# A change to a kernel

A Trainium2 kernel in Tile for eight cores. Each change is traced through the code before it is run; then its result is given, and at the end why.

## The inputs

From the reference program:

~~~python
D_MODEL = 1024
BATCH = 1
SEQ = 1024
DEPTH = 2
CTX_LEN = 256
GRID_W = 64
BLOCK = 128
WINDOW = 128
ROPE_BASE = 10000.0
EPS = 1e-6
NEG_INF = -1e30
H_A = 8
HKV_A = 2
G_A = H_A // HKV_A
HD_A = 64
SCALE_A = HD_A ** -0.5
H_B = 8
Q_LORA = 384
KV_LORA = 256
NOPE_B = 64
ROPE_B = 32
V_B = 64
SCALE_B = (NOPE_B + ROPE_B) ** -0.5
W_C = 512
CONV_K = 3
W_BRANCH = 512
IN_SIZES = (H_A * HD_A, HKV_A * HD_A, HKV_A * HD_A, W_BRANCH,
            Q_LORA, KV_LORA, ROPE_B, W_BRANCH,
            W_C, W_C, W_C, W_BRANCH,
            D_MODEL, D_MODEL, D_MODEL)
D_IN = sum(IN_SIZES)
kernel_name = "hybrid_gated_branch_diffusion_trunk"
_drawn_inputs = setup_float32
def setup_float32(seed: int = 0) -> dict:
    key = jax.random.key(0)
    ks = jax.random.split(key, 17)
    f32 = jnp.float32
    def nrm(k, shape, scale):
        return jax.random.normal(k, shape, f32) * scale
    return {
        "x": nrm(ks[0], (BATCH, SEQ, D_MODEL), 1.0),
        "c": nrm(ks[1], (BATCH, D_MODEL), 1.0),
        "ctx": nrm(ks[2], (BATCH, CTX_LEN, D_MODEL), 1.0),
        "c_ctx": nrm(ks[3], (D_MODEL,), 1.0),
        "w_mod": nrm(ks[4], (DEPTH, D_MODEL, 3 * D_MODEL), 0.5 * D_MODEL ** -0.5),
        "b_mod": nrm(ks[5], (DEPTH, 3 * D_MODEL), 0.01),
        "g_pre": 1.0 + nrm(ks[6], (DEPTH, D_MODEL), 0.05),
        "g_post": 1.0 + nrm(ks[7], (DEPTH, D_MODEL), 0.05),
        "w_in": nrm(ks[8], (DEPTH, D_MODEL, D_IN), D_MODEL ** -0.5),
        "sink": nrm(ks[9], (DEPTH, H_A), 1.0),
        "g_qa": 1.0 + nrm(ks[10], (DEPTH, Q_LORA), 0.05),
        "w_qb": nrm(ks[11], (DEPTH, Q_LORA, H_B * (NOPE_B + ROPE_B)), Q_LORA ** -0.5),
        "g_kva": 1.0 + nrm(ks[12], (DEPTH, KV_LORA), 0.05),
        "w_kvb": nrm(ks[13], (DEPTH, KV_LORA, H_B * (NOPE_B + V_B)), KV_LORA ** -0.5),
        "conv_w": nrm(ks[14], (DEPTH, CONV_K, W_C), CONV_K ** -0.5),
        "w_branch": nrm(ks[15], (DEPTH, 3, W_BRANCH, D_MODEL), W_BRANCH ** -0.5),
        "w_o": nrm(ks[16], (DEPTH, D_MODEL, D_MODEL), D_MODEL ** -0.5),
    }
def setup_float32(seed=0):
    import zlib
    import numpy as np
    out = dict(_drawn_inputs(seed))
    spreads = {}
    factors = {'b_mod': 3.01, 'g_post': 2.71, 'sink': 8.0, 'g_qa': 8.0, 'g_kva': 8.0}
    for name, (base, spread) in spreads.items():
        noise = np.random.default_rng([zlib.crc32(name.encode()), seed]).standard_normal(out[name].shape)
        drawn = base * np.exp(spread * noise) if base else spread * noise
        out[name] = jnp.asarray(drawn.astype(out[name].dtype))
    for name, factor in factors.items():
        out[name] = (out[name] * factor).astype(out[name].dtype)
    return out
def setup_inputs():
    return {k: jnp.asarray(v).astype(jnp.bfloat16) for k, v in setup_float32(0).items()}
~~~

## The kernel

This version passes the check below. Parts that the changes do not touch are left out, as marked.

~~~python
import numpy as np
import ml_dtypes
import concourse.bass as bass
from concourse import mybir
from concourse.kernels.custom_comms.mesh import tile_mesh_allgather_device, tile_mesh_alltoall_device
F16 = mybir.dt.float16
BF = mybir.dt.bfloat16
F32 = mybir.dt.float32
ALU = mybir.AluOpType
ACTF = mybir.ActivationFunctionType
AX = mybir.AxisListType.X
GROUPS = [list(range(8))]
EPS = 1e-6
TK = 160
# ... lines 15 to 27 left out
def _tables():
# ... lines 29 to 44 left out
    for r in range(8):
        t = slice(r * 128, (r + 1) * 128)
        tab[r, :, 0:128] = np.tile(ca[:, t], (4, 1))
        tab[r, :, 128:256] = np.tile(sa[:, t], (4, 1))
        C = np.concatenate([np.tile(cb[:, t], (2, 1)), np.ones((32, 32))], 1)
        S = np.concatenate([np.tile(sb[:, t], (2, 1)), np.zeros((32, 32))], 1)
        tq[:, r, :] = np.concatenate([np.ones((64, TK)), C, S], 0) * sc_b
        tab[r, 0:64, 256:416] = np.concatenate([C, S], 0)
# ... lines 53 to 77 left out
    E = np.concatenate([rot, rot2, rot, rot2], 0).T.copy()
    return tab, tq, msk.astype(ml_dtypes.bfloat16), perm.astype(np.float16), E
def kernel(tc, ins, outs):
    nc = tc.nc
    V, A, P, T = nc.vector, nc.scalar, nc.gpsimd, nc.tensor
# ... lines 83 to 101 left out
    with es:
        cp = es.enter_context(tc.tile_pool(name="const", bufs=1))
        wp = es.enter_context(tc.tile_pool(name="wring", bufs=NW))
        ap = es.enter_context(tc.tile_pool(name="act", bufs=1))
        sp = es.enter_context(tc.tile_pool(name="scr", bufs=2))
        pmm = es.enter_context(tc.tile_pool(name="pmm", bufs=3, space=bass.MemoryType.PSUM))
        pS = es.enter_context(tc.tile_pool(name="pS", bufs=3, space=bass.MemoryType.PSUM))
        pT = es.enter_context(tc.tile_pool(name="pT", bufs=1, space=bass.MemoryType.PSUM))
        pY = es.enter_context(tc.tile_pool(name="pY", bufs=1, space=bass.MemoryType.PSUM))
# ... lines 111 to 149 left out
        def after(inst, name):
# ... lines 151 to 153 left out
        def wload(l, c0, n=512, gate=None):
            win = ins["w_in"][l].rearrange("(k p) c -> p k c", p=128)
            t = wtile()
            for k in (0, 2, 4, 6):
                i = dma(t[:, k:k + 2, 0:n], win[:, k:k + 2, c0:c0 + n])
                if gate is not None and k == 0:
                    after(i, gate)
            return t
        def wload_lat(l, gate=None):
# ... lines 163 to 166 left out
            if gate is not None:
                after(i, gate)
# ... lines 169 to 182 left out
        def wload_rest(l, W, gate_at, gate):
# ... lines 184 to 202 left out
            for i in range(2):
# ... lines 204 to 206 left out
                W["o"].append(t)
# ... lines 208 to 220 left out
        pt = pT.tile([128, 512], BF, name="pt", tag="T")
        T.transpose(pt[:, 0:16], crow[:], idbf[0:16, 0:16])
        cT = pt[:, 0:16]
# ... lines 224 to 229 left out
        V.tensor_copy(out=sc4[:, 0:2, :], in_=sc[:].rearrange("p (c k) -> p c k", c=2))
# ... lines 231 to 256 left out
        for (src, n, off) in ((xin, 128, 0), (cin, 32, 128)):
            pt = pT.tile([128, 8, n], BF, name="pt", tag="T")
            for k in range(8):
                T.transpose(pt[:, k, :], src[:, k * 128:(k + 1) * 128], idbf[0:n, 0:n])
            V.tensor_copy(out=xT[:, :, off:off + n], in_=pt[:])
        pt = pT.tile([128, 512], BF, name="pt", tag="T")
        T.transpose(pt[:, 0:90], vrow[:], idbf[0:90, 0:90])
        T.transpose(pt[:, 128:152], wrow[:], idbf[0:24, 0:24])
        vec = cp.tile([128, 90], F32, name="vec")
        V.tensor_copy(out=vec[:], in_=pt[:, 0:90])
        cw = cp.tile([128, 2, 3, 4], F32, name="cw")
        V.tensor_copy(out=cw[:].rearrange("p a b c -> p (a b c)"), in_=pt[:, 128:152])
# ... lines 269 to 286 left out
        def warm(n):
            ps = mmt()
            for _ in range(n):
# ... lines 290 to 303 left out
        def parts(a, b):
            r = []
            if a < 128:
                r.append((0, a, min(b, 128)))
            if b > 128:
                r.append((1, max(a, 128), b))
# ... lines 310 to 342 left out
        def lat_norm(l, mine, st):
# ... lines 344 to 357 left out
            A.copy(mine[64:128, O_KR + a:O_KR + b], ps[64:128, 0:n])
# ... lines 359 to 364 left out
        def akv_x(l, W, h, mine):
# ... lines 366 to 373 left out
            A.copy(mine[:, O_VA:O_VA + 128], ps[:, 128:256])
# ... lines 375 to 379 left out
        def akv_c(l, W, h, mine):
# ... lines 381 to 386 left out
            A.copy(mine[:, O_KA + 128:O_KA + 160], ps[:, 0:32])
            A.copy(mine[:, O_VAC:O_VAC + 32], ps[:, 32:64])
# ... lines 389 to 396 left out
        units = []
        debt = [0.0]
        def fill(us):
            debt[0] += us
            while units and (debt[0] > 0.3 * units[0][0] or units[0][0] == 0.0):
                c, f = units.pop(0)
# ... lines 403 to 441 left out
        def layer(l, W, h, mine, Wn):
            last = l == 1
            N = 128 if last else TK
# ... lines 445 to 448 left out
            def proj_units(wts, n, rhs, evac, per, cost=None):
                us = []
                box = {}
                for i, (wt, c) in enumerate(wts):
                    def f(i=i, wt=wt, c=c):
                        o = i % per
                        if o == 0:
                            box["ps"] = mmt()
                        ps = box["ps"]
# ... lines 458 to 462 left out
                    us.append((8 * n / 1950.0, f))
                return us
            G = 2 if not last else 4
# ... lines 466 to 481 left out
            units.extend(proj_units([(W["qa"], i * 128) for i in range(4)], N, h, qa_evac, G))
# ... lines 483 to 493 left out
            units.extend(zu[:2])
            units.append((0.2, qa_rot))
            units.extend(zu[2:])
            units.extend(silu_units(W["za"], szA))
            units.extend(silu_units(W["zc"], szC))
# ... lines 499 to 501 left out
            units.extend(proj_units([(W["bc"], i * 128) for i in range(4)], N, h, bz_evac, G))
            if last:
                units[12:12] = state["late0"]
# ... lines 505 to 509 left out
            units.extend(gate_units(W["ga"], tga))
# ... lines 511 to 515 left out
            A.copy(kx[64:128], rx[64:128, :, O_KR:O_KR + 128])
# ... lines 517 to 521 left out
            def kproj(r0, rn):
# ... lines 523 to 527 left out
                A.copy(kx[0:64, r0:r0 + rn, :], pv[:, :, 0:128])
                V.tensor_copy(out=kc[0:64, r0:r0 + rn, :], in_=pv[:, :, 128:160])
            def qproj(r0, rn):
# ... lines 531 to 536 left out
                if not last:
                    V.tensor_tensor(qc[:, r0:r0 + rn, :], pv[:, :, 128:160], tq[:, r0:r0 + rn, 128:160], ALU.mult)
            def vproj(v):
# ... lines 540 to 544 left out
                A.copy(v[:, 0:8, :], ps[:].rearrange("p (t d) -> p t d", t=8))
# ... lines 546 to 551 left out
            if last:
# ... lines 553 to 574 left out
            if not last:
# ... lines 576 to 592 left out
            NC = 130 if last else 164
            zz = at([128, 4, 164], "zz")
            ccs = at([128, 4, 164], "ccs")
            def cc_evac(i0, g, pv):
                A.copy(ccs[:, i0:i0 + g, 0:NC], pv)
            def uc_evac(i0, g, pv):
                V.tensor_tensor(zz[:, i0:i0 + g, 0:NC], pv, ccs[:, i0:i0 + g, 0:NC], ALU.mult)
            units.extend(proj_units([(W["cc"], i * 128) for i in range(4)], NC, hC, cc_evac, 2))
            units.extend(proj_units([(W["uc"], i * 128) for i in range(4)], NC, hC, uc_evac, 2))
            yzA, yzB, yzC = at([128, 4, TK], "yzA"), at([128, 4, TK], "yzB"), at([128, 4, TK], "yzC")
            def conv(i):
                def f():
                    cv = sp.tile([128, 164], F32, name="cv", tag="cv")
                    c1 = cv[:, 1:NC - 1]
                    V.tensor_scalar(c1, zz[:, i, 0:NC - 2], cw[:, l, 0, i:i + 1], None, ALU.mult)
                    for t in (1, 2):
                        V.scalar_tensor_tensor(c1, zz[:, i, t:NC - 2 + t], cw[:, l, t, i:i + 1], c1, ALU.mult, ALU.add)
                    P.tensor_tensor(yzC[:, i, 0:128], cv[:, 1:129], bz[:, i, 0:128], ALU.mult)
                    if not last:
                        P.tensor_tensor(yzC[:, i, 128:160], cv[:, 131:163], bz[:, i, 128:160], ALU.mult)
                return f
            if not last:
                units.append((1.6, lambda: mod_part(1)))
            gcu = gate_units(W["gc"], tgc)
            for i in range(4):
                units.extend(gcu[2 * i:2 * i + 2])
                units.append((0.0, conv(i)))
            units.extend(gate_units(W["gb"], tgb))
            mbox = {}
            def get_macc():
                if "m" not in mbox:
                    mbox["m"] = sp.tile([128, 8, TK], F32, name="macc", tag="u", bufs=1)
                return mbox["m"]
            def merge_units(bi, yz, tg, first, n):
                us = []
                box = {}
                per = 2 if n > 128 else 4
                for dt in range(8):
                    def f(dt=dt):
                        o = dt % per
                        if o == 0:
                            box["ps"] = mmt()
                        ps = box["ps"]
# ... lines 636 to 638 left out
                        if o == per - 1:
                            c0 = dt - o
                            pv = ps[:, 0:per * n].rearrange("p (i t) -> p i t", i=per)
                            ma = get_macc()[:, c0:c0 + per, 0:n]
                            if first:
                                V.scalar_tensor_tensor(ma, tg[:, c0:c0 + per, 0:n], 1.0, pv, ALU.add, ALU.mult)
                            else:
                                tmp = sp.tile([128, 4, 128], F32, name="mb", tag="mb")
                                tv = tmp[:].rearrange("p a b -> p (a b)")[:, 0:per * n].rearrange("p (i t) -> p i t", i=per)
                                V.scalar_tensor_tensor(tv, tg[:, c0:c0 + per, 0:n], 1.0, pv, ALU.add, ALU.mult)
                                V.tensor_tensor(ma, ma, tv, ALU.add)
                    us.append((4 * n / 1950.0, f))
                return us
            if last:
                units.extend(state["late"])
            units.extend(merge_units(2, yzC, tgc, True, N))
            units.append((0.0, lambda: mbox.update(done=True)))
            slow = []
            if not last:
# ... lines 658 to 717 left out
                    P.tensor_tensor(cx["og"], cx["og"], rs[:].unsqueeze(1).broadcast_to([128, 8, 32]), ALU.mult)
                    P.tensor_tensor(xT[:, :, 128:160], xT[:, :, 128:160], cx["og"], ALU.add)
                    cx["sq"] = sp.tile([128, 8, 32], BF, name="sqc", tag="sqc")
                    P.tensor_tensor(cx["sq"][:], xT[:, :, 128:160], xT[:, :, 128:160], ALU.mult)
                def c_h():
                    rs = c_rs(o1024, 8, EPS)
                    t = c_tmp()
                    P.tensor_tensor(t, xT[:, :, 128:160], rs[:].unsqueeze(1).broadcast_to([128, 8, 32]), ALU.mult)
                    P.tensor_tensor(t, t, bc(av[:, 1, :, 1]), ALU.mult)
                    cx["h"] = sp.tile([128, 8, 32], F16, name="hnc", tag="m16c", bufs=1)
                    P.tensor_tensor(cx["h"][:], t, bc(modc[:, 1, 0:8, 1]), ALU.add)
                def c_lat():
                    hh, wkv = cx["h"], Wn["kv"]
                    ps = mmt()
                    for k in range(8):
                        for i in range(2):
                            T.matmul(ps[:, i * 32:(i + 1) * 32], lhsT=wkv[:, k, i * 128:(i + 1) * 128], rhs=hh[:, k, :],
                                     start=(k == 0 and i == 0), stop=(k == 7), skip_group_check=True)
                        T.matmul(ps[:, 128:160], lhsT=Wn["kr"][:, k, :], rhs=hh[:, k, :], start=False, stop=(k == 7),
                                 skip_group_check=True)
                        T.matmul(ps[:, 64:96], lhsT=wkv[:, k, 256:384], rhs=hh[:, k, :], start=False, stop=(k == 7),
                                 skip_group_check=True)
                        T.matmul(ps[:, 96:128], lhsT=wkv[:, k, 384:512], rhs=hh[:, k, :], start=False, stop=(k == 7),
                                 skip_group_check=True)
                    lc32 = c_tmp()
                    cx["l"] = lc32
                    A.copy(lc32[:, 0:5, :], ps[:, 0:160].rearrange("p (i t) -> p i t", i=5))
                    cx["sq"] = sp.tile([128, 8, 32], BF, name="sqc", tag="sqc")
                    P.tensor_tensor(cx["sq"][:, 0:2, :], lc32[:, 0:2, :], lc32[:, 0:2, :], ALU.mult)
                    cx["R"] = sp.tile([64, TK], F32, name="R", tag="R")
                    P.tensor_copy(out=cx["R"][0:32, 0:32], in_=lc32[0:32, 4, :])
                    P.memset(cx["R"][32:64, 0:32], 0.0)
                    P.tensor_copy(out=mn[:, O_KA + 128:O_KA + 160], in_=lc32[:, 2, :])
                    P.tensor_copy(out=mn[:, O_VAC:O_VAC + 32], in_=lc32[:, 3, :])
                def c_norm():
                    lc32 = cx["l"]
                    ps = mmt()
                    T.matmul(ps[:, 0:32], lhsT=Er[:], rhs=cx["R"][:, 0:32], start=True, stop=True)
                    A.copy(mn[64:128, O_KR + 128:O_KR + 160], ps[64:128, 0:32])
                    rs = c_rs(o256, 2, EPS)
                    for i in range(2):
                        P.tensor_scalar(lc32[:, i, :], lc32[:, i, :], gkva[:, 2 + i:3 + i], None, ALU.mult)
                        P.tensor_tensor(mn[:, O_LK + i * TK + 128:O_LK + i * TK + 160], lc32[:, i, :], rs[:], ALU.mult)
                slow = [c_init, c_merge(1, yzB, tgb), c_merge(0, yzA, tga), c_out(0), c_out(1)]
            nqt = 8 if last else 10
            lpB, nmB = at([128, 10, 3], "lpB", F32), at([128, 10, 3], "nmB", F32)
            lpA, nmA = at([128, 8, 3], "lpA", F32), at([128, 8, 3], "nmA", F32)
            V.memset(lpA[:], 1.0)
            V.tensor_copy(out=nmA[:, :, 2], in_=nsink[:, 8 * l:8 * l + 8])
            acc = {}
            ysend = at([64, 8, 128], "ysend")
            yR = at([64, 8, 128], "yR")
            ysc, yRc = at([64, 8, 32], "ysc"), at([64, 8, 32], "yRc")
            vctx = at([128, 2, 128], "vctx")
            yc_cc = None if last else Gather(yRc[:], ysc[:], "yc", rearrange="R p S t -> S p R t")
            def weights(E, key, nm3, l3, n):
                tag = key[0]
                nf = sp.tile([128, 4], F32, name="nf", tag="nf" + tag)[:, 0:n]
                g = sp.tile([128, 4, 3], F32, name="g", tag="g" + tag)
                gv = g[:, 0:n, :]
                lf = sp.tile([128, 4, 3], F32, name="lf", tag="lf" + tag)[:, 0:n, :]
                V.tensor_reduce(nf, nm3, axis=AX, op=ALU.min)
                V.tensor_tensor(gv, nf.unsqueeze(2).broadcast_to([128, n, 3]), nm3, ALU.subtract)
                A.activation(gv, gv, ACTF.Exp)
                E.tensor_tensor(lf, l3, gv, ALU.mult)
                if E is V:
                    V.tensor_reduce(nf, lf, axis=AX, op=ALU.add)
                else:
                    P.tensor_tensor(nf, lf[:, :, 0], lf[:, :, 1], ALU.add)
                    P.tensor_tensor(nf, nf, lf[:, :, 2], ALU.add)
                acc[key] = (g, nf, n)
            def norm_weights(E, key):
                g, nf, n = acc[key]
                gv = g[:, 0:n, :]
                V.reciprocal(nf, nf)
                E.tensor_tensor(gv, gv, nf.unsqueeze(2).broadcast_to([128, n, 3]), ALU.mult)
                return g
            def combine(E, out, y, g, n, C):
                yv = y[:, 0:n, 0:64 * C].rearrange("p t (c d) -> p t c d", c=C)
                E.tensor_tensor(yv, yv, g[:, 0:n, 0:C].unsqueeze(3).broadcast_to([128, n, C, 64]), ALU.mult)
# ... lines 798 to 806 stand in the diff
                        if t >= 8:
                            T.matmul(S[:, 0:256], lhsT=qcf[:, (t - 8) * 128:(t - 7) * 128], rhs=kcf, start=True, stop=True)
                            return S[:, 0:256]
                        q = qxf[:, t * 128:(t + 1) * 128]
                        if c < 2:
                            T.matmul(S[:], lhsT=q, rhs=kxf[:, c * 512:(c + 1) * 512], start=True, stop=True)
                            return S[:]
                        T.matmul(S[:, 0:256], lhsT=q, rhs=kcf, start=True, stop=True)
                        return S[:, 0:256]
                    def pv(prT):
                        if c == 0:
                            box["y"] = pY.tile([128, 192], F32, name="y", tag="Y")
                        y = box["y"]
                        k0, n = (4 * c, 4 if c < 2 else 2) if t < 8 else (8, 2)
                        for j in range(n):
                            T.matmul(y[:, c * 64:(c + 1) * 64], lhsT=prT[:, j * 128:(j + 1) * 128], rhs=vB[:, k0 + j, :],
                                     start=(j == 0), stop=(j == n - 1))
# ... lines 824 to 843 stand in the diff
                else:
# ... lines 845 to 861 stand in the diff
            def open_y():
                while not last and "mod1" not in state:
                    c, f = units.pop(0)
                    f()
                state["y"] = Gather(yR[:], ysend[:], "y", rearrange="R p S t -> S p R t")
            def vctx_make():
                pt = pT.tile([128, 2, 128], F16, name="pt", tag="T")
                for kt in range(2):
                    T.transpose(pt[:, kt, :], vcT[:, kt * 4:(kt + 1) * 4, :].rearrange("p r t -> p (r t)"), id16[:])
                V.tensor_copy(out=vctx[:], in_=pt[:])
            def a_job(hh):
                kv, j, b, box = hh // 4, hh // 2, (hh % 2) * 64, {}
                def c0():
                    S = smt()
                    T.matmul(S[:, 0:384], lhsT=qAr[b:b + 64, j, :], rhs=kd[b:b + 64, kv, 0:384], start=True,
                             stop=False, skip_group_check=True)
                    T.matmul(S[:, 0:128], lhsT=id16[:], rhs=msk[:, 0:128], start=False, stop=False, skip_group_check=True)
                    T.matmul(S[:, 256:384], lhsT=id16[:], rhs=msk[:, 128:256], start=False, stop=True, skip_group_check=True)
                    return S[:, 0:384]
                def c1():
                    S = smt()
                    T.matmul(S[:, 0:256], lhsT=qAr[b:b + 64, j, :], rhs=kd[b:b + 64, kv, 384:640], start=True, stop=True)
                    return S[:, 0:256]
                def mk(c):
                    def pv(prT):
                        if c == 0:
                            box["y"] = pY.tile([128, 192], F32, name="y", tag="Y")
                        y = box["y"]
                        src, n = (vwin, 3) if c == 0 else (vctx, 2)
                        for k in range(n):
                            T.matmul(y[:, c * 64:(c + 1) * 64], lhsT=prT[:, k * 128:(k + 1) * 128],
                                     rhs=src[:, k, kv * 64:(kv + 1) * 64], start=(k == 0), stop=(k == n - 1))
                        if c == 1:
                            grp = hh // 4
                            if ("A", grp) not in acc:
                                acc["A", grp] = sp.tile([128, 4, 128], F32, name="yA", tag="yA")
                            A.copy(acc["A", grp][:, hh % 4, :], y[:, 0:128])
                    return dict(S=(c0, c1)[c], nm=nmA[:, hh, c:c + 1], lp=lpA[:, hh, c:c + 1], n=3 - c, pv=pv, after=[])
                return [mk(0), mk(1)]
            def a_w(h0, n, E):
                hs = slice(h0, h0 + n)
                weights(E, ("A", "w", h0), nmA[:, hs, :], lpA[:, hs, :], n)
            def a_mul(h0, n, E):
                g = norm_weights(E, ("A", "w", h0))
                y16 = sp.tile([128, 4, 64], F16, name="yA16", tag="yA16")
                acc["yA16", h0] = y16
                combine(E, y16[:, 0:n, :], acc["A", h0 // 4][:, h0 % 4:h0 % 4 + n, :], g, n, 2)
            def a_put(h0, n):
                y16 = acc["yA16", h0]
                pt = pT.tile([128, 512], F16, name="pt", tag="T")
                for i in range(n // 2):
                    T.transpose(pt[:, i * 128:(i + 1) * 128], y16[:, 2 * i:2 * i + 2, :].rearrange("p a d -> p (a d)"), id16[:])
                V.tensor_tensor(yzA[:, h0 // 2:(h0 + n) // 2, 0:128], pt[:, 0:64 * n].rearrange("p (i t) -> p i t", i=n // 2),
                                szA[:, h0 // 2:(h0 + n) // 2, 0:128], ALU.mult)
            def ac_job(half):
                def c0():
                    S = smt()
                    for i in range(4):
                        hh = half * 4 + i
                        b = (hh % 2) * 64
                        T.matmul(S[i * 32:(i + 1) * 32, 0:256], lhsT=qA[b:b + 64, hh // 2, 128:160],
                                 rhs=kd[b:b + 64, half, 384:640], start=True, stop=True, tile_position=(b, i * 32))
                    return S[:, 0:256]
                def pv(prT):
                    y = pY.tile([128, 192], F32, name="y", tag="Y")[:, 0:64]
                    for i in range(4):
                        for kt in range(2):
                            T.matmul(y[i * 32:(i + 1) * 32, :], lhsT=prT[:, kt * 128 + i * 32:kt * 128 + (i + 1) * 32],
                                     rhs=vctx[:, kt, half * 64:half * 64 + 64], start=(kt == 0), stop=(kt == 1),
                                     tile_position=(0, i * 32))
                    if half == 0:
                        acc["yC"] = sp.tile([128, 2, 64], F32, name="yC", tag="sqc")
                    A.copy(acc["yC"][:, half, :], y)
                return [dict(S=c0, nm=nmC[:, half, 0:1], lp=lpC[:, half, 0:1], n=2, pv=pv, after=[])]
            def ac_w():
                weights(P, ("A", "c"), nmC[:], lpC[:], 2)
            def ac_mul():
                g = norm_weights(P, ("A", "c"))
                y16 = sp.tile([128, 4, 64], F16, name="yA16", tag="yA16")
                acc["yC16"] = y16
                P.tensor_tensor(y16[:, 0:2, :], acc["yC"][:], g[:, 0:2, 0:1].broadcast_to([128, 2, 64]), ALU.mult)
            def ac_put():
                pz = pY.tile([128, 192], F32, name="y", tag="Y")
                for half in range(2):
                    for i in range(4):
                        b = (i % 2) * 64
                        T.matmul(pz[b:b + 64, half * 64 + (i // 2) * 32:half * 64 + (i // 2) * 32 + 32],
                                 lhsT=acc["yC16"][:, half, :], rhs=id16[:, i * 32:(i + 1) * 32],
                                 start=True, stop=True, tile_position=(0, b))
                V.tensor_tensor(yzA[:, :, 128:160], pz[:, 0:128].rearrange("p (i t) -> p i t", i=4), szA[:, :, 128:160], ALU.mult)
            def yzb_make():
                yRo = at([128, 4, 128], "yRo", tag="ccs")
                V.tensor_tensor(yzB[0:64, :, 0:128], yR[:, 0::2, :], szB[0:64, :, 0:128], ALU.mult)
                V.tensor_copy(out=yRo[64:128], in_=yR[:, 1::2, :])
                V.tensor_tensor(yzB[64:128, :, 0:128], yRo[64:128], szB[64:128, :, 0:128], ALU.mult)
                units.extend(merge_units(1, yzB, tgb, False, 128))
            if not last:
                nmC, lpC = at([128, 2, 3], "nmC", F32), at([128, 2, 3], "lpC", F32)
                P.memset(lpC[:, :, 1:2], 1.0)
                P.memset(lpC[:, :, 2:3], 0.0)
                for i in range(4):
                    for half in range(2):
# ... lines 964 to 991 stand in the diff
                wsum[0] -= w
            def get(i):
                return seq[i] if 0 <= i < len(seq) else None
            for i in range(-3, len(seq) + 1):
                c2, c1, c0, cm = get(i + 3), get(i + 2), get(i), get(i - 1)
                if c2 is not None:
                    c2["ps"] = c2["S"]()
                if c1 is not None:
                    S = c1["ps"]
                    V.tensor_reduce(c1["nm"], S, axis=AX, op=ALU.max, negate=True)
                    c1["pr"] = sp.tile([128, 512], F16, name="pr", tag="pr", bufs=3)
                    A.activation(c1["pr"][:, 0:S.shape[-1]], S, ACTF.Exp, bias=c1["nm"], accum_out=c1["lp"])
                if c0 is not None:
                    n = c0["n"]
                    pt = pT.tile([128, 512], F16, name="pt", tag="T")
                    for k in range(n):
                        T.transpose(pt[:, k * 128:(k + 1) * 128], c0["pr"][:, k * 128:(k + 1) * 128], id16[:])
                    c0["prT"] = sp.tile([128, 512], F16, name="prT", tag="prT", bufs=3)
                    V.tensor_copy(out=c0["prT"][:, 0:n * 128], in_=pt[:, 0:n * 128])
                    fill_pt(n / 2)
                if cm is not None:
                    cm["pv"](cm["prT"])
                    for f in cm["after"]:
                        f()
                    if c0 is not None:
                        fill_pt(n / 2)
                if slow and "done" in mbox:
# ... lines 1019 to 1025 stand in the diff
                slow.pop(0)()
            A.activation(junk0[:], ept[:, 0:1], ACTF.Abs_reciprocal_sqrt)
            m16 = at([128, 8, 128], "m16", tag="ysend")
            def merge(a, b):
                n = b - a
                for c0 in (0, 4):
                    ps = mmt()
                    for i in range(4):
                        for k in range(4):
                            T.matmul(ps[:, i * n:(i + 1) * n], lhsT=W["br"][0][:, k, (c0 + i) * 128:(c0 + i + 1) * 128],
                                     rhs=yzA[:, k, a:b], start=(k == 0), stop=(k == 3))
                    pv = ps[:, 0:4 * n].rearrange("p (i t) -> p i t", i=4)
                    tmp = sp.tile([128, 4, 128], F32, name="mb", tag="mb")
                    tv = tmp[:, :, 0:n]
                    V.scalar_tensor_tensor(tv, tga[:, c0:c0 + 4, a:b], 1.0, pv, ALU.add, ALU.mult)
                    V.tensor_tensor(m16[:, c0:c0 + 4, a:b], get_macc()[:, c0:c0 + 4, a:b], tv, ALU.add)
            if last:
                merge(0, 128)
                fin = sp.tile([128, 1024], BF, name="fin", tag="yB")
                ss = sp.tile([128, 2], F32, name="ss", tag="ss")
                po = []
                for c in range(2):
                    ps = smt()
                    for k in range(8):
                        T.matmul(ps[:], lhsT=m16[:, k, 0:128], rhs=W["o"][c][:, k, :], start=(k == 0), stop=(k == 7))
                    j_ = sp.tile([128, 512], BF, name="junk", tag="sq")
                    A.activation(j_[:], ps[:], ACTF.Square, accum_out=ss[:, c:c + 1])
                    po.append(ps)
                s1 = sp.tile([128, 1], F32, name="s1", tag="s1")
                V.tensor_tensor(s1[:], ss[:, 0:1], ss[:, 1:2], ALU.add)
                rf = sp.tile([128, 1], F32, name="rf", tag="rf")
                A.activation(rf[:], s1[:], ACTF.Abs_reciprocal_sqrt, bias=epsb[float(16 * EPS)], scale=1.0 / 1024)
                for c in range(2):
                    sl = slice(c * 512, (c + 1) * 512)
                    t = sp.tile([128, 512], F32, name="tf", tag="u", bufs=1)
                    V.scalar_tensor_tensor(t[:], po[c][:], rf[:], ggrow[:, sl], ALU.mult, ALU.mult)
                    V.tensor_tensor(fin[:, sl], t[:], xtok[:, sl], ALU.add)
                return fin
            hn = ap.tile([128, 8, TK], F16, name="h", tag="h")
            mn, lat_cc = state["mn"], state["cc"]
            def out_mm(a, b):
                n = b - a
                ogt = sp.tile([128, 8, 64], F32, name="og", tag="yA")
                og = [ogt[:, 0:4, :], ogt[:, 4:8, :]]
                sq = sp.tile([128, 8, 64], BF, name="sq", tag="sq")
                g0 = (a >= 128) * 1
                for c0 in (0, 4):
                    ps = smt() if c0 == 0 else mmt()
                    for i in range(4):
                        for k in range(8):
                            T.matmul(ps[:, i * n:(i + 1) * n], lhsT=W["o"][c0 // 4][:, k, i * 128:(i + 1) * 128],
                                     rhs=m16[:, k, a:b], start=(k == 0), stop=(k == 7))
                    pv = ps[:, 0:4 * n].rearrange("p (i t) -> p i t", i=4)
                    A.activation(sq[:, c0:c0 + 4, 0:n], pv, ACTF.Square)
                    V.tensor_tensor(og[c0 // 4], pv, gg[:, l, c0:c0 + 4, g0:g0 + 1].broadcast_to([128, 4, n]), ALU.mult)
                return og, sq
            def out_stats(a, b, sq):
                return rms_stats(sq, 8, o1024, 16 * EPS, b - a)
            def out_res(a, b, og, rs):
                n = b - a
                for c0 in (0, 4):
                    o = og[c0 // 4][:, :, 0:n]
                    V.tensor_tensor(o, o, rs[:, 0:n].unsqueeze(1).broadcast_to([128, 4, n]), ALU.mult)
                    V.tensor_tensor(xT[:, c0:c0 + 4, a:b], xT[:, c0:c0 + 4, a:b], o, ALU.add)
            H0, H1 = (0, 64), (64, 128)
            merge(*H0)
            c_res()
            merge(*H1)
            og0, sq0 = out_mm(*H0)
            rs0 = out_stats(*H0, sq0)
            c_h()
            og1, sq1 = out_mm(*H1)
            out_res(*H0, og0, rs0)
            rs1 = out_stats(*H1, sq1)
            c_lat()
            warm(2)
            rh0 = h_stats(*H0)
            out_res(*H1, og1, rs1)
            warm(2)
            rh1 = h_stats(*H1)
# ... lines 1106 to 1117 left out
            def xtok_unit(k0):
                def f():
# ... lines 1120 to 1122 left out
                    A.copy(xtok[:, k0 * 128:(k0 + 4) * 128], ps[:])
                return f
            def ggt_unit():
# ... lines 1126 to 1128 left out
                A.copy(ggT[:], ps[0:8, 0:128])
                P.tensor_tensor(ggrow[0:8, :].rearrange("p (k t) -> p k t", k=8), ggT[:].unsqueeze(1).broadcast_to([8, 8, 128]),
                                id32[0:8, 0:8].unsqueeze(2).broadcast_to([8, 8, 128]), ALU.mult)
            def ggrow_unit():
                pss = []
                for c in range(2):
                    ps = mmt()
                    T.matmul(ps[:], lhsT=ones32[0:8, :], rhs=ggrow[0:8, c * 512:(c + 1) * 512], start=True, stop=True)
                    pss.append(ps)
                for c in range(2):
                    A.copy(ggrow[:, c * 512:(c + 1) * 512], pss[c][:])
# ... lines 1140 to 1147 left out
~~~

## The check

Each version is built for the chip and then run in the instruction-level simulator with its race detector on. The run must end, and the outputs must be finite and agree with the reference within bounds. A version can fail by a data race, a semaphore race, a deadlock, NaN or inf, wrong values, a read of memory that it has not written, or a refusal by the build. The simulator fills memory that was never written with NaN and refuses most reads of bytes that still belong to an earlier tile. Tile gives a tile its slot at its first write; tiles of one tag take their slots in the order in which the code first writes them, while other ready work may be reordered; a deadlock over slots is found when the kernel is built.

## Change 1, to the kernel above

~~~diff
--- before.py
+++ after.py
@@ -798,9 +798,10 @@
                 if C == 3:
                     E.tensor_tensor(yv[:, :, 0, :], yv[:, :, 0, :], yv[:, :, 1, :], ALU.add)
                 E.tensor_tensor(out, yv[:, :, 0, :], yv[:, :, C - 1, :], ALU.add)
+            BG = ((0, 0, 4), (1, 4, 3), (2, 7, 1), (3, 8, 2))
             def b_job(t):
                 C = 3 if t < 8 else 1
-                grp, box = t // 4, {}
+                (grp, t0, _), box = next(g for g in BG if g[1] <= t < g[1] + g[2]), {}
                 def mk(c):
                     def f():
                         S = smt()
@@ -824,20 +825,19 @@
                         if c == C - 1:
                             if ("B", grp) not in acc:
                                 acc["B", grp] = sp.tile([128, 4, 192], F32, name="yB", tag="yB")
-                            A.copy(acc["B", grp][:, t % 4, 0:64 * C], y[:, 0:64 * C])
+                            A.copy(acc["B", grp][:, t - t0, 0:64 * C], y[:, 0:64 * C])
                     return dict(S=f, nm=nmB[:, t, c:c + 1], lp=lpB[:, t, c:c + 1],
                                 n=4 if (t < 8 and c < 2) else 2, pv=pv, after=[])
                 return [mk(c) for c in range(C)]
             def b_w(grp, E):
-                ts = slice(grp * 4, grp * 4 + 4)
-                weights(E, ("B", "w", grp), nmB[:, ts, :], lpB[:, ts, :], 4)
+                _, t0, n = BG[grp]
+                weights(E, ("B", "w", grp), nmB[:, t0:t0 + n, :], lpB[:, t0:t0 + n, :], n)
             def b_mul(grp, E):
-                n = 4 if grp < 2 else 2
-                ts = slice(grp * 4, grp * 4 + n)
+                n = BG[grp][2]
                 y = acc["B", grp]
                 y16 = sp.tile([128, 4, 64], F16, name="y16", tag="y16")
                 acc["y16", grp] = y16
-                if grp == 2:
+                if grp == 3:
                     rl = sp.tile([128, 2], F32, name="rl", tag="rl")
                     V.reciprocal(rl[:], lpB[:, 8:10, 0])
                     V.tensor_tensor(y16[:, 0:2, :], y[:, 0:2, 0:64], rl[:].unsqueeze(2).broadcast_to([128, 2, 64]), ALU.mult)
@@ -845,17 +845,17 @@
                     g = norm_weights(E, ("B", "w", grp))
                     combine(E, y16[:, 0:n, :], y, g, n, 3)
             def b_send(grp):
-                n = 4 if grp < 2 else 2
+                _, t0, n = BG[grp]
                 y16 = acc["y16", grp]
                 pt = pT.tile([64, 4, 128], F16, name="pt", tag="T")
                 for i in range(n):
                     T.transpose(pt[:, i, :], y16[:, i, :], id16[:])
-                if grp == 2:
+                if grp == 3:
                     V.tensor_copy(out=ysc[:], in_=pt[:, 0:2, :].rearrange("p c (r t) -> p (c r) t", r=4))
                     yc_cc.send()
                     return
-                V.tensor_copy(out=ysend[:, grp * 4:grp * 4 + 4, :], in_=pt[:])
-                if grp == 1:
+                V.tensor_copy(out=ysend[:, t0:t0 + n, :], in_=pt[:, 0:n, :])
+                if grp == 2:
                     state["y"].send()
                     if not last:
                         state["cc"] = Gather(every[:, 1:9, :], mn[:], "lat", repeat="R p f -> S p R f")
@@ -964,28 +964,43 @@
                         c = half * 4 + i
                         P.tensor_copy(out=nmC[i * 32:(i + 1) * 32, half, 1:3],
                                       in_=nsink[i * 32:(i + 1) * 32, c:c + 1].broadcast_to([32, 2]))
-                plan = b_job(8) + b_job(9) + b_job(0) + [lambda: b_mul(2, V), vctx_make] + ac_job(0) + [lambda: b_send(2)] + \
-                    ac_job(1) + b_job(1)[0:0]
-                b1 = b_job(1)
-                plan += [ac_w] + b1[0:2] + [ac_mul] + b1[2:] + a_job(0) + [ac_put]
+                order = ["b8", "b9", "b0", "c0", "c1", "b1", "a0", "b2", "a1"]
             else:
-                plan = b_job(0) + b_job(1) + [vctx_make] + a_job(0)
-            b4, b5, b6, a6, a7 = b_job(4), b_job(5), b_job(6), a_job(6), a_job(7)
-            plan += b_job(2) + a_job(1) + b_job(3) + a_job(2) + [lambda: b_w(0, P)] + b4[0:2] + [lambda: b_mul(0, P)] + b4[2:] + \
-                a_job(3) + [open_y, lambda: a_w(0, 4, P)] + b5[0:2] + [lambda: b_send(0), lambda: a_mul(0, 4, P)] + b5[2:] + \
-                a_job(4) + b6 + [lambda: a_put(0, 4)] + b_job(7) + [lambda: b_w(1, V)] + \
-                a_job(5) + [lambda: b_mul(1, V)] + a6[0:1] + [lambda: b_send(1), lambda: a_w(4, 2, P)] + a6[1:] + \
-                a7[0:1] + [lambda: a_mul(4, 2, P)] + a7[1:]
-            seq = []
-            for c in plan:
-                if isinstance(c, dict):
-                    seq.append(c)
-                else:
-                    seq[-1]["after"].append(c)
-            seq[-2]["after"].append(yzb_make)
-            wsum = [sum(c["n"] for c in seq) - (3 if last else 8)]
+                order = ["b0", "b1", "a0", "b2", "a1"]
+            order += ["b3", "a2", "b4", "b5", "a3", "b6", "b7", "a4", "a5", "a6", "a7"]
+            seq, end = [], {}
+            for name in order:
+                seq += {"a": a_job, "b": b_job, "c": ac_job}[name[0]](int(name[1])) if not (last and name[0] == "c") else []
+                end[name] = len(seq) - 1
+            def hook(name, d, f):
+                seq[end[name] + d]["after"].append(f)
+            hook("b0", 0, vctx_make)
+            if not last:
+                hook("b9", 1, lambda: b_mul(3, V))
+                hook("b9", 2, lambda: b_send(3))
+                hook("c1", 0, ac_w)
+                hook("c1", 2, ac_mul)
+                hook("c1", 3, ac_put)
+            hook("b3", 1, lambda: b_w(0, P))
+            hook("b3", 3, lambda: b_mul(0, P))
+            hook("b3", 7, lambda: b_send(0))
+            hook("a3", 1, lambda: a_w(0, 4, P))
+            hook("a3", 3, lambda: a_mul(0, 4, P))
+            hook("a3", 5, lambda: a_put(0, 4))
+            hook("b5", 0, open_y)
+            hook("b6", 1, lambda: b_w(1, P))
+            hook("b6", 2, lambda: b_mul(1, P))
+            hook("b7", 1, lambda: b_w(2, V))
+            hook("b7", 1, lambda: b_send(1))
+            hook("b7", 1, lambda: b_mul(2, V))
+            hook("b7", 2, lambda: b_send(2))
+            hook("a5", 1, lambda: a_w(4, 2, P))
+            hook("a6", 0, lambda: a_mul(4, 2, P))
+            hook("a6", 0, yzb_make)
+            hook("a7", 0, lambda: a_put(4, 2))
+            wsum = [sum(c["n"] for c in seq) - (3 if last else 6)]
             def fill_pt(w):
-                if "done" not in mbox:
+                if units:
                     fill((sum(c for c, _ in units) - debt[0]) * w / max(wsum[0], w))
                 else:
                     warm(2)
@@ -1019,7 +1034,6 @@
                     slow.pop(0)()
             a_w(6, 2, V)
             a_mul(6, 2, V)
-            a_put(4, 2)
             fill_all()
             a_put(6, 2)
             while slow:
~~~

### Trace

1. Hunks in order.
 - `BG` and `b_job`: t 0-3, 4-6, 7 and 8-9 become groups 0 to 3 (tag `yB`); the slot index becomes `t - t0`.
 - `b_w`, `b_mul`: read `nmB`/`lpB` rows `t0:t0+n`; the reciprocal-only branch moves to group 3.
 - `b_send`: copies `n` blocks to `ysend[:, t0:t0+n]`; group 2 now sends `y`, group 3 sends `yc`.
 - Plan: `order`, `end` and `hook` replace it. a3 follows b5 and a4 follows b7; `ac_put`, `b_send(3)`, `yzb_make`, `open_y` and `a_put(4, 2)` move. `wsum` subtracts 6, not 8, in layer 0.
 - `fill_pt`: tests `units` instead of "done".
 - Tail: `a_put(4, 2)` leaves the code after the loop.

2. Sequence numbers. In layer 0, b8=0, b9=1, b0=2-4, c0=5, c1=6, b1=7-9, a0=10-11, b2=12-14, a1=15-16, b3=17-19, a2=20-21, b4=22-24, b5=25-27, a3=28-29, b6=30-32, b7=33-35, a4=36-37, a5=38-39, a6=40-41, a7=42-43. The expression `seq += X if ... else []` adds a list either way. The largest hook is `end["a7"]`, index 43, in range. Layer 1 has b0 at 0-2 and skips the b9 and c1 hooks.

3. Do groups read scores before they exist? Hooks run at stage `cm`, after that entry's `pv`; the reduce and Exp run three entries ahead. `b_w(0)` runs at 20 with b3 ending at 19; `b_w(1)` at 33 with b6 ending at 32; `b_w(2)` at 36 with b7 ending at 35. `b_mul(0)` is at 22, `b_mul(1)` at 34 and `b_mul(2)` at 36, each after its last `A.copy(acc["B", grp]...)`. `b_mul(3)` at 2 follows entry 1. All sources are written first.

4. Ring `yB`, two slots (`sp` bufs=2). First writes: group 3 at 0, group 0 at 4, group 1 at 24, group 2 at 35. Group 1 needs group 3 read out: `b_mul(3)` at 2. Group 2 needs group 0 read out: `b_mul(0)` at 22. Both reads precede the new first write. Layer 1 has three tiles, and group 2 follows `b_mul(0)` there too. `fin` comes afterwards.

5. `y16`: written at 2, 22, 34, 36; read by `b_send` at 3, 26, 36, 37. The third tile (34) follows the read at 3. The fourth (`b_mul(2)` at 36) follows the read at 26. Weight tags `gB`, `nfB`, `lfB` are written at 20, 33, 36; the third needs group 0's combine at 22. `gA` tiles are at 6, 30, 40 and after the loop; users end at 8, 32, 41 in order. `yA16` is written at 8, 32, 41 and after the loop, with the read by `ac_put` at 9 and the `a_put` reads at 34, 43. No slot cycle forms.

6. Sizes. `pt[:, 0:n, :]` copies 3 blocks for group 1 and 1 for group 2, exactly those transposed. `ysend` receives 0:4, 4:7, 7:8, all eight. `combine` with n=1 uses `y[:, 0:1, 0:192]` and `g[:, 0:1, 0:3]`, legal shapes. Group 1's arithmetic moves to `P`: operands `yB`, `g`, `lf`, `y16` are SBUF tiles, so the Trainium skill's PSUM page, which bars GpSimd from PSUM, is respected.

7. PSUM tag `Y` has one buffer. Could `ac_put` at 9 open `pz` while b1's `y` lives? Entry 9 is b1's c=2, whose `pv` has already issued the `A.copy` out of `y`; the next `y` opens at 10. c0 and c1 come after b0's copy at 4. The slot is handed on in order.

8. `ac_put` runs two entries earlier (9, formerly 11). Is `szA` written by then? Its writer is `silu_units(W["za"], szA)` in `units`. Layer-0 `wsum` is 4 + 80 + 4 + 40 - 6 = 122. At i=10, before the hooks, 28 + 1.5 = 29.5 has been paced, 24 percent. The listed units cost roughly 39 us: 52 projections at 0.656, 8 merges at 0.33, plus 1.6 and small items. That is about 9.4 us. Through za, with four z units ahead, the need is about 12 × 0.656 + 0.2 = 8.1 us. `fill` also pops at 0.3 of a cost, and any consumption before the loop only adds. The bodies at 483-493 are left out, so this closes with modest room.

9. `vctx_make` moves in layer 1 from b1 to b0's end; its reader a0's second chunk comes later. `vcT`'s writer is left out, but layer 0 reads it at the same place.

10. `b_send(0)` at 26 writes `ysend` before `open_y` at 27 builds `Gather(yR[:], ysend[:], ...)`. Does this lose data or leave the send nameless? `state["y"].send()` is at 37, after `open_y` and after all three copies. Local writes before the collective is built expose nothing to peers; the `Gather` body is left out. `yR` is still first touched through the constructor. The forced `mod1` pops occur inside `open_y` as before.

11. `yzb_make` at 41 writes `yRo` on tag `ccs`, one buffer. Could cc/uc units still be pending? At i=42, stage `c0` calls `fill_pt(1.5)` with `wsum` 5 - 6 = -1, so everything left is popped before the hooks. In layer 1 `wsum` is 2 there, so only a small remainder is possible, all from the final merges that follow cc and uc. `ccs` has no later reader.

12. Now `yzb_make` extends `units` and `fill_pt` pops them in the loop. Could a half-finished four-unit `box["ps"]` stay open while `slow` cycles `pmm`'s three buffers? After the hooks `fill_pt(1.5)` sees `wsum` -2.5 (0.5 in layer 1), so `max(wsum[0], w)` is w and all eight merges pop together. FIFO order puts them after the `first=True` merges that write `macc`. `warm` runs only with `units` empty. Closed.

13. Does waiting for `yR` at 41 wedge a core? The send is at 37, ahead of every consumer, on all cores alike; nothing before the send needs the receive.

14. `a_put(4, 2)` at 43 reads the `y16` from `a_mul` at 41, which uses `a_w` at 40 and heads 4, 5 done at 39. It writes `yzA` columns 2:3, before `merge`.

15. Forecast: no printed line yields a fault. The riskiest new access is `ac_put`'s earlier read of `szA`, closed by the pacing in `fill((sum(c for c, _ in units) - debt[0]) * w / max(wsum[0], w))`; the early `ysend` write is closed by `send()` at 37. A pass is expected, with residual doubt in the omitted bodies.

Verdict before the run: it passes the check (chance of passing: 82 in 100).

### Result

The version passed the check.

## Why change 1 passed

A near version deadlocked:

~~~text
concourse.bass_interp.DeadlockException: Deadlock detected!
Tile y_1149 (needed by I-1150, InstMatmult from kernel.py::948) is waiting for a slot of tag 'Y' of pool 'pY' (bufs=1); all of that tag's slots are held by y_1145.
Tile w_510 (needed by I-511, InstDMACopy from kernel.py::153) is waiting for a slot of tag 'w' (without tag= or offset=, a tile's tag is its name) of pool 'wring' (bufs=8); all of that tag's slots are held by w_472, w_477, w_482, w_487, w_490, w_495, w_500, w_505.
If the tiles on a line above must be live at the same time, raise bufs= for their tag or give some of them another tag.
[cut]
~~~

From that version to this one:

~~~diff
--- before.py
+++ after.py
@@ -981,5 +981,5 @@
                 hook("c1", 0, ac_w)
                 hook("c1", 2, ac_mul)
-                hook("c1", 4, ac_put)
+                hook("c1", 3, ac_put)
             hook("b3", 1, lambda: b_w(0, P))
             hook("b3", 3, lambda: b_mul(0, P))
~~~

The place most easily broken is the slot of `pY`, tag `Y`, `bufs=1`, which `ac_put` takes for `pz`. In layer 0, `end["c1"]` is 6, so `hook("c1", 3, ac_put)` attaches to entry 9, the c=2 chunk of b1. Its `pv` ends with `A.copy(acc["B", grp][:, t - t0, 0:64 * C], y[:, 0:64 * C])`, the last read of that `y`, and hooks run after `pv`. So `pz` follows a finished tile.

With `4` the hook attached to entry 10, the first chunk of a0. That `pv` opens `y` at `if c == 0:`, and only the c=1 chunk at entry 11 finishes it and copies it out. `pz` must then be written while a0's `y` holds the only slot. The message shows this: y_1149, needed by I-1150, an InstMatmult, waits for a slot held by y_1145. Likely y_1149 is `pz` and y_1145 a0's `y`, whose remaining matmuls stand behind the `ac_put` matmuls. The w_510 line is likely a consequence. The rule, from code and message: a one-slot tag cannot open a second tile while the first is still open and its remaining matmuls stand behind those of the second. The replaced plan placed `ac_put` after all of `a_job(0)`, also between tiles.

On a chip. No chip run of this version is shown, and a pass in the simulator leaves that open.

The trace in hindsight. The forecast was right; step 7 decided it.

Step 8, "28 + 1.5 = 29.5": at i=0 `cm` is None, so entry 0 fills only half, giving 28.5, about 23 percent.

Step 11, "wsum 5 - 6 = -1" and "2 there": with that missed half, 0 in layer 0 and 4 in layer 1.

Step 12, "-2.5 (0.5 in layer 1)": -1.5 and 2.5. So "w and all eight merges pop together" is false in layer 1, where that call offers 1.5/2.5 of the remainder and the first `fill_pt` at i=39, with `wsum` 1 and w 1, offers the rest.

The pass settles the earlier `szA` read, which rested on left-out unit bodies, and the `vcT` and `Gather` doubts in the simulator.

To carry over. When a hook that allocates from a one-buffer tag is moved by an entry, check whether the entry it lands on closes its job's tile of that tag or leaves it open for a later chunk.
